# A change to a kernel

A Trainium2 kernel in Tile. Each change is traced through the code before it is run; then its result is given, and at the end why.

## The inputs

From the reference program:

~~~python
D_MODEL = 2048
BATCH = 1
SEQ = 256
DEPTH = 1
D_MIX = D_MODEL
A_HEADS = 4
A_HEAD_DIM = 128
A_VDIM = 2 * A_HEAD_DIM
A_WIDTH = A_HEADS * A_VDIM
Q_BLOCK = 128
M_HEADS = 4
M_QK_DIM = 128
M_VDIM = 256
M_WIDTH = M_HEADS * M_VDIM
M_CHUNK = 128
CONV_K = 4
GATE_CAP = 15.0
D_FF = 256 * ((8 * D_MODEL // 3 + 255) // 256)
EPS = 1e-6
SPLIT_SIZES = [
    A_HEADS * 2 * A_HEAD_DIM,
    A_HEADS * 2 * A_HEAD_DIM,
    A_WIDTH,
    M_HEADS * M_QK_DIM,
    M_HEADS * M_QK_DIM,
    M_WIDTH,
    M_WIDTH,
    M_HEADS,
    M_HEADS,
]
N_IN = sum(SPLIT_SIZES)
kernel_name = 'hymba_style_diffattn_mlstm_macaron'
_drawn_inputs = setup_inputs
def setup_inputs(seed: int = 0) -> dict:
    key = jax.random.key(seed)
    ks = jax.random.split(key, 24)
    f32 = jnp.float32
    def nrm(k, shape, scale):
        return jax.random.normal(k, shape, f32) * scale
    def gain(k, shape):
        return 1.0 + 0.02 * jax.random.normal(k, shape, f32)
    f_bias = jnp.linspace(3.0, 6.0, M_HEADS, dtype=f32)[None, :] + nrm(ks[13], (DEPTH, M_HEADS), 0.1)
    return {
        'x': nrm(ks[0], (BATCH, SEQ, D_MODEL), 1.0),
        'ffn1_norm': gain(ks[1], (DEPTH, D_MODEL)),
        'ffn1_w_gate': nrm(ks[2], (DEPTH, D_MODEL, D_FF), D_MODEL ** -0.5),
        'ffn1_w_up': nrm(ks[3], (DEPTH, D_MODEL, D_FF), D_MODEL ** -0.5),
        'ffn1_w_down': nrm(ks[4], (DEPTH, D_FF, D_MODEL), D_FF ** -0.5),
        'mix_norm': gain(ks[5], (DEPTH, D_MODEL)),
        'w_in': nrm(ks[6], (DEPTH, D_MODEL, N_IN), D_MODEL ** -0.5),
        'lam_q1': nrm(ks[7], (DEPTH, A_HEAD_DIM), 0.1),
        'lam_k1': nrm(ks[8], (DEPTH, A_HEAD_DIM), 0.1),
        'lam_q2': nrm(ks[9], (DEPTH, A_HEAD_DIM), 0.1),
        'lam_k2': nrm(ks[10], (DEPTH, A_HEAD_DIM), 0.1),
        'attn_head_norm': gain(ks[11], (DEPTH, A_HEADS, A_VDIM)),
        'conv_w': nrm(ks[12], (DEPTH, CONV_K, 1, 2 * M_HEADS * M_QK_DIM), CONV_K ** -0.5),
        'conv_b': nrm(ks[14], (DEPTH, 2 * M_HEADS * M_QK_DIM), 0.01),
        'b_igate': nrm(ks[15], (DEPTH, M_HEADS), 0.1),
        'b_fgate': f_bias,
        'mlstm_head_norm': gain(ks[16], (DEPTH, M_HEADS, M_VDIM)),
        'w_out': nrm(ks[17], (DEPTH, D_MIX, D_MODEL), D_MIX ** -0.5),
        'ffn2_norm': gain(ks[18], (DEPTH, D_MODEL)),
        'ffn2_w_gate': nrm(ks[19], (DEPTH, D_MODEL, D_FF), D_MODEL ** -0.5),
        'ffn2_w_up': nrm(ks[20], (DEPTH, D_MODEL, D_FF), D_MODEL ** -0.5),
        'ffn2_w_down': nrm(ks[21], (DEPTH, D_FF, D_MODEL), D_FF ** -0.5),
        'final_norm': gain(ks[22], (D_MODEL,)),
    }
def setup_inputs(seed=0):
    import zlib
    import numpy as np
    out = dict(_drawn_inputs(seed))
    spreads = {}
    factors = {'ffn1_norm': 5.133,
     'mix_norm': 2.869,
     'lam_k1': 3.802,
     'lam_q2': 3.709,
     'attn_head_norm': 142.518,
     'conv_b': 64.0,
     'b_igate': 200.0,
     'mlstm_head_norm': 188.994,
     'ffn2_norm': 28.343,
     'final_norm': 22.564}
    for name, (base, spread) in spreads.items():
        noise = np.random.default_rng([zlib.crc32(name.encode()), seed]).standard_normal(out[name].shape)
        drawn = base * np.exp(spread * noise) if base else spread * noise
        out[name] = __import__('jax').numpy.asarray(drawn.astype(out[name].dtype))
    for name, factor in factors.items():
        out[name] = (out[name] * factor).astype(out[name].dtype)
    return out
~~~

## The kernel

This version passes the check below.

~~~python
import math
from contextlib import ExitStack
import concourse.bass as bass
import concourse.tile as tile
from concourse import mybir
from concourse._compat import with_exitstack
F32 = mybir.dt.float32
F32R = mybir.dt.float32r
BF16 = mybir.dt.bfloat16
AF = mybir.ActivationFunctionType
ALU = mybir.AluOpType
AX = mybir.AxisListType
PSUM = bass.MemoryType.PSUM
P = 128
D = 2048
S = 256
NT = S // P
KD = D // P
F = 5632
KF = F // P
CW = 512
NH = 4
DK = 128
VD = 256
EPS = 1e-6
CAP = 15.0
LAM_INIT = 0.8 - 0.6 * math.exp(0.0)
NEG = -1.0e30
UK = 2
AHEAD = 400
WARM = 8
G_FFN1, G_MIX, G_FFN2, G_CW, G_CB, G_ATT, G_ML = 0, 16, 32, 48, 80, 88, 96
N_PAR = 104
@with_exitstack
def tile_trunk_layer(ctx: ExitStack, tc: tile.TileContext, x, xt, par, bias_if, lamv, fnorm,
                     wg1, wu1, wd1, wqk0, wqk1, wqk2, win, wout, wg2, wu2, wd2, out):
    nc = tc.nc
    const = ctx.enter_context(tc.tile_pool(name="const", bufs=1))
    big = ctx.enter_context(tc.tile_pool(name="big", bufs=1))
    hidp = ctx.enter_context(tc.tile_pool(name="hidp", bufs=22))
    wr = ctx.enter_context(tc.tile_pool(name="wr", bufs=5))
    wsp = ctx.enter_context(tc.tile_pool(name="wsp", bufs=3))
    work = ctx.enter_context(tc.tile_pool(name="work", bufs=2))
    small = ctx.enter_context(tc.tile_pool(name="small", bufs=2))
    ps_acc = ctx.enter_context(tc.tile_pool(name="ps_acc", bufs=4, space=PSUM))
    ps_tr = ctx.enter_context(tc.tile_pool(name="ps_tr", bufs=2, space=PSUM))
    ps_mx = ctx.enter_context(tc.tile_pool(name="ps_mx", bufs=2, space=PSUM))
    wqk = [wqk0, wqk1, wqk2]
    uid = [0]
    def nm(s):
        uid[0] += 1
        return f"{s}_{uid[0]}"
    prm = const.tile([P, N_PAR], F32, name="prm")
    nc.scalar.dma_start(prm, par)
    zeros = const.tile([P, CW], BF16, name="zeros")
    nc.vector.memset(zeros, 0.0)
    nc.scalar.copy(zeros[0:1, 0:1], zeros[0:1, 1:2])
    warm = ps_tr.tile([P, CW], F32, tag="tr", name="warm")
    for _ in range(WARM):
        nc.tensor.matmul(warm, zeros[:, 0:P], zeros, start=True, stop=True)
    ident = const.tile([P, P], F32, name="ident")
    nc.gpsimd.memset(ident, 0.0)
    nc.gpsimd.affine_select(out=ident, in_=ident, compare_op=ALU.not_equal, fill=1.0, base=0,
                            pattern=[[-1, P]], channel_multiplier=1)
    ones = const.tile([P, P], F32, name="ones")
    nc.gpsimd.memset(ones, 1.0)
    upper = const.tile([P, P], F32, name="upper")
    nc.gpsimd.affine_select(out=upper, in_=ones, compare_op=ALU.is_ge, fill=0.0, base=0,
                            pattern=[[1, P]], channel_multiplier=-1)
    mhalf = const.tile([P, 8], F32, name="mhalf")
    nc.gpsimd.memset(mhalf, -0.5)
    ident_b = const.tile([P, P], BF16, name="ident_b")
    nc.vector.tensor_copy(ident_b, ident)
    mask_qk = const.tile([P, P], BF16, name="mask_qk")
    nc.gpsimd.memset(mask_qk, 0.0)
    nc.gpsimd.affine_select(out=mask_qk, in_=mask_qk, compare_op=ALU.is_ge, fill=NEG, base=0,
                            pattern=[[-1, P]], channel_multiplier=1)
    mask_kq = const.tile([P, P], BF16, name="mask_kq")
    nc.gpsimd.memset(mask_kq, 0.0)
    nc.gpsimd.affine_select(out=mask_kq, in_=mask_kq, compare_op=ALU.is_ge, fill=NEG, base=0,
                            pattern=[[1, P]], channel_multiplier=-1)
    nsel = const.tile([NH, NH, P], F32, name="nsel")
    nc.vector.tensor_scalar(nsel, ident[0:NH, 0:NH].unsqueeze(2).to_broadcast([NH, NH, P]),
                            -1.0, None, op0=ALU.mult)
    xres = big.tile([P, NT, D], F32, name="xres")
    def split_gain(src, gcol, hi, lo):
        nc.scalar.activation(hi, src, AF.Copy, scale=prm[:, gcol:gcol + 1])
        nc.vector.scalar_tensor_tensor(lo, src, prm[:, gcol:gcol + 1], hi.bitcast(F32),
                                       op0=ALU.mult, op1=ALU.subtract)
    def split(src, hi, lo):
        nc.scalar.copy(hi, src)
        nc.vector.tensor_tensor(out=lo, in0=src, in1=hi.bitcast(F32), op=ALU.subtract)
    def pair_tiles(pool, tag, shape):
        return (pool.tile(shape, F32R, tag=tag + "h", name=nm(tag + "h")),
                pool.tile(shape, F32R, tag=tag + "l", name=nm(tag + "l")))
    def load_w(src, pieces=1):
        uk, n = src.shape[1], src.shape[2]
        raw = wr.tile([P, uk, n], F32, tag="raw", name=nm("raw"))
        hi = wsp.tile([P, uk, n], F32R, tag="wh", name=nm("wh"))
        lo = wsp.tile([P, uk, n], F32R, tag="wl", name=nm("wl"))
        with tc.high_priority(offset=AHEAD):
            step = uk // pieces
            for t in range(0, uk, step):
                nc.sync.dma_start(raw[:, t:t + step, :], src[:, t:t + step, :])
            for t in range(0, uk, step):
                split(raw[:, t:t + step, :], hi[:, t:t + step, :], lo[:, t:t + step, :])
        return hi, lo
    def mm3(acc, lh, ll, rh, rl, first, last):
        nc.tensor.matmul(acc, lh, rh, start=first, stop=False)
        nc.tensor.matmul(acc, lh, rl, start=False, stop=False)
        nc.tensor.matmul(acc, ll, rh, start=False, stop=last)
    def linear(xp, w, nk, between=None, last_units=1, ahead=None):
        n = w.shape[3]
        accs = [ps_acc.tile([P, CW], F32, tag="acc", name=nm("acc"))[:, 0:n] for _ in range(NT)]
        def products(hb, u, rh, rl):
            sl = slice(hb * P, (hb + 1) * P)
            for t in range(UK):
                k = u * UK + t
                xh, xl = xp[k // 4]
                mm3(accs[hb], xh[:, k % 4, sl], xl[:, k % 4, sl], rh[:, t, :], rl[:, t, :],
                    k == 0, k == nk - 1)
        nu = nk // UK
        tail = []
        for u in range(nu):
            if between is not None and u == between[0]:
                between[1]()
            if ahead is not None:
                ahead(u)
            rh, rl = load_w(w[u], UK if ahead is not None and u == 0 else 1)
            products(0, u, rh, rl)
            if u < nu - last_units:
                products(1, u, rh, rl)
            else:
                tail.append((u, rh, rl))
        for t in tail:
            products(1, *t)
        return accs
    def rsq(ssum, n, div, name):
        v = small.tile([P, n], F32, tag="rsq_v", name=nm("rsqv"))
        nc.vector.tensor_scalar(v, ssum, 1.0 / div, EPS, op0=ALU.mult, op1=ALU.add)
        r = small.tile([P, n], F32, tag=name, name=nm(name))
        nc.gpsimd.tensor_tensor(out=r, in0=v, in1=mhalf[:, 0:n], op=ALU.pow)
        return r
    def square_sum(src, acc, scale=1.0):
        j = work.tile([P, CW], F32, tag="junk", name=nm("junk"), bufs=1)
        nc.scalar.activation(j[:, 0:src.shape[-1]], src, AF.Square, scale=scale, accum_out=acc)
    def finish_norm(parts):
        tot = small.tile([P, NT], F32, tag="tot", name=nm("tot"))
        nc.vector.tensor_reduce(out=tot, in_=parts, axis=AX.X, op=ALU.add)
        return rsq(tot, NT, float(D), "rstd")
    def chunk_to_xt(c, gbase, xp):
        hi, lo = pair_tiles(big, f"xt{c}", [P, 4, S])
        xp[c] = (hi, lo)
        for j in range(0, 4, 2):
            tr = ps_tr.tile([P, 2, S], F32, tag="tr", name=nm("tr"))
            for i in range(2):
                for hb in range(NT):
                    nc.tensor.transpose(tr[:, i, hb * P:(hb + 1) * P],
                                        xres[:, hb, c * CW + (j + i) * P:c * CW + (j + i + 1) * P],
                                        ident)
            for i in range(2):
                split_gain(tr[:, i, :], gbase + 4 * c + j + i, hi[:, j + i, :], lo[:, j + i, :])
    def residual(accs, c, scale, parts):
        for hb in range(NT):
            xs = xres[:, hb, c * CW:(c + 1) * CW]
            nc.vector.scalar_tensor_tensor(xs, accs[hb], scale, xs, op0=ALU.mult, op1=ALU.add)
            square_sum(xs, parts[:, hb, c:c + 1])
    def swiglu(xp, rstd, wg, wu, wd, first_between=None, ahead=None):
        hid = []
        for c in range(F // CW):
            ag = linear(xp, wg[c], KD, first_between if c == 0 else None,
                        ahead=ahead if c == 0 else None)
            r = rstd()
            sg = []
            for hb in range(NT):
                s = work.tile([P, CW], F32, tag="sg", name=nm("sg"))
                nc.scalar.activation(s, ag[hb], AF.Silu, scale=r[:, hb:hb + 1])
                sg.append(s)
            au = linear(xp, wu[c], KD)
            hs = []
            for hb in range(NT):
                h = work.tile([P, CW], F32, tag="hidv", name=nm("hidv"))
                nc.vector.scalar_tensor_tensor(h, au[hb], r[:, hb:hb + 1], sg[hb],
                                               op0=ALU.mult, op1=ALU.mult)
                hs.append(h)
            hi = hidp.tile([P, 4, S], F32R, tag="hid", name=nm("hidh"))
            lo = hidp.tile([P, 4, S], F32R, tag="hid", name=nm("hidl"))
            for j in range(0, 4, 2):
                tr = ps_tr.tile([P, 2, S], F32, tag="tr", name=nm("tr"))
                for i in range(2):
                    for hb in range(NT):
                        nc.tensor.transpose(tr[:, i, hb * P:(hb + 1) * P],
                                            hs[hb][:, (j + i) * P:(j + i + 1) * P], ident)
                split(tr, hi[:, j:j + 2, :], lo[:, j:j + 2, :])
            hid.append((hi, lo))
        return hid
    xp1 = {}
    def load_xt(u):
        k = u * UK
        c, o = k // 4, k % 4
        if o == 0:
            xp1[c] = pair_tiles(big, f"xt{c}", [P, 4, S])
        hi, lo = xp1[c]
        raw = hidp.tile([P, UK, S], F32, tag="hid", name=nm("xraw"))
        with tc.high_priority(offset=AHEAD):
            nc.sync.dma_start(raw, xt[:, k:k + UK, :])
            for t in range(UK):
                split_gain(raw[:, t, :], G_FFN1 + k + t, hi[:, o + t, :], lo[:, o + t, :])
        if u == KD // UK - 1:
            for hb in range(NT):
                nc.sync.dma_start(xres[:, hb, :], x[hb * P:(hb + 1) * P, :])
    parts1 = small.tile([P, NT, 4], F32, tag="parts", name="parts1")
    r1 = {}
    def rstd1():
        if not r1:
            for hb in range(NT):
                for c in range(4):
                    square_sum(xres[:, hb, c * CW:(c + 1) * CW], parts1[:, hb, c:c + 1])
            r1[0] = finish_norm(parts1)
        return r1[0]
    hid = swiglu(xp1, rstd1, wg1, wu1, wd1, ahead=load_xt)
    def mixt(shape, dt=F32, name="mx"):
        return hidp.tile(shape, dt, tag="hid", name=nm(name))
    bif = const.tile([P, 8], F32, name="bif")
    nc.scalar.dma_start(bif, bias_if.partition_broadcast(P))
    lv = mixt([P, 4, P], name="lv")
    nc.scalar.dma_start(lv, lamv.partition_broadcast(P))
    nc.vector.tensor_tensor(out=lv[:, 0:2, :], in0=lv[:, 0:2, :], in1=lv[:, 2:4, :], op=ALU.mult)
    lsum = const.tile([P, 2], F32, name="lsum")
    nc.vector.tensor_reduce(out=lsum, in_=lv[:, 0:2, :], axis=AX.X, op=ALU.add)
    lexp = const.tile([P, 2], F32, name="lexp")
    nc.scalar.activation(lexp, lsum, AF.Exp)
    nlam = const.tile([P, 1], F32, name="nlam")
    nc.vector.tensor_tensor(out=nlam, in0=lexp[:, 1:2], in1=lexp[:, 0:1], op=ALU.subtract)
    nc.vector.tensor_scalar(nlam, nlam, -LAM_INIT, None, op0=ALU.add)
    gatt = const.tile([P, 8], F32, name="gatt")
    nc.vector.tensor_scalar(gatt, prm[:, G_ATT:G_ATT + 8], 1.0 - LAM_INIT, None, op0=ALU.mult)
    parts2 = small.tile([P, NT, 4], F32, tag="parts", name="parts2")
    xp2 = {}
    for c in range(4):
        accs = linear(hid, wd1[c], KF)
        residual(accs, c, 0.5, parts2)
        if c < 3:
            chunk_to_xt(c, G_MIX, xp2)
    rm = {}
    def rstd2():
        if not rm:
            rm[0] = finish_norm(parts2)
        return rm[0]
    def evac(accs, dst):
        r = rstd2()
        for hb in range(NT):
            nc.scalar.activation(dst[hb], accs[hb], AF.Copy, scale=r[:, hb:hb + 1])
    def col_transposes(srcs, nct):
        t = mixt([P, nct, S], name="colT")
        for j in range(0, nct, 2):
            tr = ps_tr.tile([P, 2, S], F32, tag="tr", name=nm("tr"))
            for i in range(2):
                for hb in range(NT):
                    nc.tensor.transpose(tr[:, i, hb * P:(hb + 1) * P],
                                        srcs[hb][:, (j + i) * P:(j + i + 1) * P], ident)
            nc.scalar.copy(t[:, j:j + 2, :], tr)
        return t
    def proj_T(c):
        accs = linear(xp2, win[c], KD)
        t = mixt([P, NT, CW], name="pj")
        evac(accs, [t[:, hb, :] for hb in range(NT)])
        return col_transposes([t[:, hb, :] for hb in range(NT)], 4)
    def conv_silu(src, i0):
        acc = mixt([P, NH, S], name="cv")
        for h in range(NH):
            i = i0 + h
            w = lambda j: prm[:, G_CW + j * 8 + i:G_CW + j * 8 + i + 1]
            a = acc[:, h, :]
            nc.vector.tensor_scalar(a, src[:, h, :], w(3), prm[:, G_CB + i:G_CB + i + 1],
                                    op0=ALU.mult, op1=ALU.add)
            for d in (1, 2, 3):
                nc.vector.scalar_tensor_tensor(a[:, d:], src[:, h, :S - d], w(3 - d), a[:, d:],
                                               op0=ALU.mult, op1=ALU.add)
        o = mixt([P, NH, S], name="cvs")
        nc.scalar.activation(o, acc, AF.Silu)
        return o
    mT = [mixt([P, NH, S], name="mT") for _ in range(2)]
    gp = const.tile([P, NT, 8], F32, name="gp")
    done = 0
    for c, w in enumerate(wqk):
        accs = linear(xp2, w, KD, (6, lambda: chunk_to_xt(3, G_MIX, xp2)) if c == 0 else None)
        off = 8 if c == 0 else 0
        nct = (w.shape[3] - off) // P
        r = rstd2()
        if c == 0:
            for hb in range(NT):
                nc.vector.scalar_tensor_tensor(gp[:, hb, :], accs[hb][:, 0:8], r[:, hb:hb + 1], bif,
                                               op0=ALU.mult, op1=ALU.add)
        t = mixt([P, NT, CW], name="pj")
        evac([a[:, off:] for a in accs], [t[:, hb, 0:nct * P] for hb in range(NT)])
        for j in range(nct):
            i = done + j
            tr = ps_tr.tile([P, S], F32, tag="tr", name=nm("tr"))
            for hb in range(NT):
                nc.tensor.transpose(tr[:, hb * P:(hb + 1) * P], t[:, hb, j * P:(j + 1) * P], ident)
            nc.scalar.copy(mT[i // NH][:, i % NH, :], tr)
        done += nct
    mq = conv_silu(mT[0], 0)
    mk = conv_silu(mT[1], 4)
    def ct(shape, name):
        return const.tile(shape, F32, name=name)
    gt = ct([P, NT, 8], "gt")
    nc.scalar.activation(gt, gp, AF.Tanh, scale=1.0 / CAP)
    ig = ct([P, NT, NH], "ig")
    nc.vector.tensor_scalar(ig, gt[:, :, 0:NH], CAP, None, op0=ALU.mult)
    fg = ct([P, NT, NH], "fg")
    nc.vector.tensor_scalar(fg, gt[:, :, NH:8], CAP, None, op0=ALU.mult)
    fa = ct([P, NT, NH], "fa")
    nc.vector.scalar_tensor_tensor(fa, fg, -1.0, fg, op0=ALU.mult, op1=ALU.max)
    fu = ct([P, NT, NH], "fu")
    nc.scalar.activation(fu, fa, AF.Exp, scale=-1.0)
    fd = ct([P, NT, NH], "fd")
    nc.vector.tensor_scalar(fd, fu, 2.0, None, op0=ALU.add)
    nc.vector.reciprocal(fd, fd)
    fs = ct([P, NT, NH], "fs")
    nc.vector.tensor_tensor(out=fs, in0=fu, in1=fd, op=ALU.mult)
    fs2 = ct([P, NT, NH], "fs2")
    nc.vector.tensor_tensor(out=fs2, in0=fs, in1=fs, op=ALU.mult)
    fq = ct([P, NT, NH], "fq")
    nc.vector.tensor_scalar(fq, fs2, 1.0 / 17.0, None, op0=ALU.mult)
    for n in (15, 13, 11, 9, 7, 5, 3):
        nc.vector.scalar_tensor_tensor(fq, fq, 1.0 / n, fs2, op0=ALU.add, op1=ALU.mult)
    nc.vector.scalar_tensor_tensor(fq, fq, 1.0, fs, op0=ALU.add, op1=ALU.mult)
    lf = ct([P, NT, NH], "lf")
    nc.vector.tensor_scalar(lf, fg, 0.0, None, op0=ALU.min)
    nc.vector.scalar_tensor_tensor(lf, fq, -2.0, lf, op0=ALU.mult, op1=ALU.add)
    mb = ps_mx.tile([P, CW], F32, tag="mx", name="mb")
    lf8 = lf.rearrange("p a b -> p (a b)")
    nc.tensor.matmul(mb[:, 0:8], upper, lf8, start=True, stop=True)
    nc.tensor.matmul(mb[:, 8:16], ones, lf8, start=True, stop=True)
    nc.tensor.matmul(mb[0:NH, 16:17], lf[:, 0, :], ones[:, 0:1], start=True, stop=True)
    bcol = ct([P, 20], "bcol")
    nc.vector.tensor_copy(bcol[:, 0:16], mb[:, 0:16])
    blast = ct([NH, 1], "blast")
    nc.vector.tensor_copy(blast, mb[0:NH, 16:17])
    gcol = ct([P, NT, NH], "gcol")
    nc.vector.tensor_tensor(out=gcol, in0=ig, in1=bcol[:, 0:8].rearrange("p (a b) -> p a b", a=NT),
                            op=ALU.subtract)
    gx = ct([P, NH], "gx")
    nc.vector.tensor_tensor(out=gx, in0=gcol[:, 0, :], in1=bcol[:, 8:12], op=ALU.add)
    mg = ps_mx.tile([P, CW], F32, tag="mx", name="mg")
    for hb in range(NT):
        nc.tensor.transpose(mg[0:NH, hb * P:(hb + 1) * P], gcol[:, hb, :], ident)
    sc = [ct([NH, NT, 64 + P], f"scan{i}") for i in range(2)]
    for b in sc:
        nc.gpsimd.memset(b[:, :, 0:64], NEG)
    nc.vector.tensor_copy(sc[0][:, :, 64:], mg[0:NH, 0:S].rearrange("p (a b) -> p a b", a=NT))
    cur = 0
    for d in (1, 2, 4, 8, 16, 32, 64):
        nc.vector.tensor_tensor(out=sc[1 - cur][:, :, 64:], in0=sc[cur][:, :, 64:],
                                in1=sc[cur][:, :, 64 - d:64 + P - d], op=ALU.max)
        cur = 1 - cur
    smax = sc[cur]
    mrow = ct([NH, S], "mrow")
    nc.vector.tensor_scalar(mrow[:, 0:P], smax[:, 0, 64:], 0.0, None, op0=ALU.max)
    m1 = ct([NH, 1], "m1")
    nc.vector.tensor_tensor(out=m1, in0=mrow[:, P - 1:P], in1=blast, op=ALU.add)
    nc.vector.tensor_scalar(mrow[:, P:S], smax[:, 1, 64:], m1, None, op0=ALU.max)
    mm = ps_mx.tile([P, CW], F32, tag="mx", name="mmc")
    for hb in range(NT):
        nc.tensor.transpose(mm[:, hb * NH:(hb + 1) * NH], mrow[:, hb * P:(hb + 1) * P],
                            ident[0:NH, 0:NH])
    mcol = ct([P, 8], "mcol")
    nc.vector.tensor_tensor(out=mcol, in0=mm[:, 0:8], in1=bcol[:, 0:8], op=ALU.add)
    enm = ct([P, 8], "enm")
    nc.scalar.activation(enm, mcol, AF.Exp, scale=-1.0)
    sws = []
    for h in range(NH):
        rr = ps_mx.tile([P, CW], F32, tag="mx", name=nm("rr"))
        nc.tensor.matmul(rr[:, 0:S], nsel[:, h, :], mrow, start=True, stop=False)
        nc.tensor.matmul(rr[:, 0:P], ident_b, mask_kq, start=False, stop=True)
        nc.tensor.matmul(rr[:, S:S + P], nsel[:, h, :], mrow[:, P:S], start=True, stop=False)
        nc.tensor.matmul(rr[:, S:S + P], ident_b, mask_kq, start=False, stop=True)
        e = mixt([P, 3 * P], name="dec")
        nc.scalar.activation(e[:, 0:P], rr[:, 0:P], AF.Exp, bias=gcol[:, 0, h:h + 1])
        nc.scalar.activation(e[:, P:S], rr[:, P:S], AF.Exp, bias=gx[:, h:h + 1])
        nc.scalar.activation(e[:, S:S + P], rr[:, S:S + P], AF.Exp, bias=gcol[:, 1, h:h + 1])
        st = ps_mx.tile([P, CW], F32, tag="mx", name=nm("st"))
        nc.tensor.matmul(st[:, 0:S], mk[:, h, 0:P], mq[:, h, :], start=True, stop=True)
        nc.tensor.matmul(st[:, S:S + P], mk[:, h, P:S], mq[:, h, P:S], start=True, stop=True)
        nc.vector.scalar_tensor_tensor(e, st[:, 0:3 * P], DK ** -0.5, e, op0=ALU.mult, op1=ALU.mult)
        sws.append(e)
    def proj_tok(c0):
        ts = [mixt([P, 2, CW], name="pt") for _ in range(NT)]
        for j in range(2):
            accs = linear(xp2, win[c0 + j], KD)
            evac(accs, [ts[hb][:, j, :] for hb in range(NT)])
        return [t.rearrange("p a b -> p (a b)") for t in ts]
    mv = proj_tok(0)
    den8 = ct([P, NT, NH], "den8")
    hms = [mixt([P, NH, VD], name="hm") for _ in range(NT)]
    for h in range(NH):
        for hb in range(NT):
            ps = ps_mx.tile([P, CW], F32, tag="mx", name=nm("num"))
            if hb == 0:
                ops = [(sws[h][:, 0:P], mv[0])]
            else:
                ops = [(sws[h][:, P:S], mv[0]), (sws[h][:, S:S + P], mv[1])]
            for n, (l, v) in enumerate(ops):
                nc.tensor.matmul(ps[:, 0:VD], l, v[:, h * VD:(h + 1) * VD], start=n == 0,
                                 stop=n == len(ops) - 1)
            for n, (l, v) in enumerate(ops):
                nc.tensor.matmul(ps[:, VD:VD + 1], l, ones[:, 0:1], start=n == 0,
                                 stop=n == len(ops) - 1)
            nc.vector.tensor_copy(hms[hb][:, h, :], ps[:, 0:VD])
            nc.vector.tensor_copy(den8[:, hb, h:h + 1], ps[:, VD:VD + 1])
    dd = ct([P, 8], "dd")
    den8f = den8.rearrange("p a b -> p (a b)")
    nc.vector.scalar_tensor_tensor(dd, den8f, -1.0, den8f, op0=ALU.mult, op1=ALU.max)
    nc.vector.tensor_tensor(out=dd, in0=dd, in1=enm, op=ALU.max)
    nc.vector.reciprocal(dd, dd)
    ssm = ct([P, 8], "ssm")
    for hb in range(NT):
        for h in range(NH):
            i = hb * NH + h
            square_sum(hms[hb][:, h, :], ssm[:, i:i + 1], scale=dd[:, i:i + 1])
    rmh = rsq(ssm, 8, float(VD), "rmh")
    fm = ct([P, 8], "fm")
    nc.vector.tensor_tensor(out=fm, in0=rmh, in1=dd, op=ALU.mult)
    qT, kT = [], []
    for g in range(2):
        qT.append(proj_T(2 + g))
        kT.append(proj_T(4 + g))
    sca = DK ** -0.5
    wts = []
    for h in range(NH):
        q, k, o = qT[h // 2], kT[h // 2], 2 * (h % 2)
        mx = small.tile([P, 4], F32, tag="amx", name=nm("amx"))
        sm = small.tile([P, 4], F32, tag="asm", name=nm("asm"))
        e = mixt([P, 2, 3 * P], name="aexp")
        for hb in range(NT):
            n = (hb + 1) * P
            ps = ps_mx.tile([P, 2, S], F32, tag="mx", name=nm("sc"))
            for c in range(2):
                nc.tensor.matmul(ps[:, c, 0:n], q[:, o + c, hb * P:(hb + 1) * P], k[:, o + c, 0:n],
                                 start=True, stop=False)
                nc.tensor.matmul(ps[:, c, n - P:n], ident_b, mask_qk, start=False, stop=True)
            m = mx[:, 2 * hb:2 * hb + 2]
            nc.vector.tensor_reduce(out=m, in_=ps[:, :, 0:n], axis=AX.X, op=ALU.max)
            nc.vector.tensor_scalar(m, m, -sca, None, op0=ALU.mult)
            for c in range(2):
                nc.scalar.activation(e[:, c, hb * P:hb * P + n], ps[:, c, 0:n], AF.Exp, scale=sca,
                                     bias=mx[:, 2 * hb + c:2 * hb + c + 1],
                                     accum_out=sm[:, 2 * hb + c:2 * hb + c + 1])
        nc.vector.reciprocal(sm, sm)
        w = mixt([P, 3 * P], name="aw")
        for hb in range(NT):
            n = (hb + 1) * P
            nl = small.tile([P, 1], F32, tag="nl", name=nm("nl"))
            nc.vector.tensor_tensor(out=nl, in0=sm[:, 2 * hb + 1:2 * hb + 2], in1=nlam, op=ALU.mult)
            sl = slice(hb * P, hb * P + n)
            nc.vector.tensor_scalar(w[:, sl], e[:, 1, sl], nl, None, op0=ALU.mult)
            nc.vector.scalar_tensor_tensor(w[:, sl], e[:, 0, sl], sm[:, 2 * hb:2 * hb + 1], w[:, sl],
                                           op0=ALU.mult, op1=ALU.add)
        tr = ps_tr.tile([P, CW], F32, tag="tr", name=nm("tr"))
        for b in range(3):
            nc.tensor.transpose(tr[:, b * P:(b + 1) * P], w[:, b * P:(b + 1) * P], ident)
        wt = mixt([P, 3 * P], name="awT")
        nc.vector.tensor_copy(wt, tr[:, 0:3 * P])
        wts.append(wt)
    yT = []
    def y_tiles():
        yT.append((mixt([P, 4, S], F32R, "yh"), mixt([P, 4, S], F32R, "yl")))
        return yT[-1]
    def y_transposes(halves, kt, gain):
        hi, lo = yT[kt // 4]
        tr = ps_tr.tile([P, 2, S], F32, tag="tr", name=nm("tr"))
        for i in range(2):
            for hb in range(NT):
                nc.tensor.transpose(tr[:, i, hb * P:(hb + 1) * P], halves[hb][:, i * P:(i + 1) * P],
                                    ident)
        for i in range(2):
            j = (kt + i) % 4
            g = gain[:, (kt + i) % 8:(kt + i) % 8 + 1]
            nc.scalar.activation(hi[:, j, :], tr[:, i, :], AF.Copy, scale=g)
            nc.vector.scalar_tensor_tensor(lo[:, j, :], tr[:, i, :], g, hi[:, j, :].bitcast(F32),
                                           op0=ALU.mult, op1=ALU.subtract)
    av = proj_tok(6)
    for h in range(NH):
        if h % 2 == 0:
            y_tiles()
        ps = ps_mx.tile([P, NT, VD], F32, tag="mx", name=nm("av"))
        vs = [v[:, h * VD:(h + 1) * VD] for v in av]
        nc.tensor.matmul(ps[:, 0, :], wts[h][:, 0:P], vs[0], start=True, stop=True)
        nc.tensor.matmul(ps[:, 1, :], wts[h][:, P:S], vs[0], start=True, stop=False)
        nc.tensor.matmul(ps[:, 1, :], wts[h][:, S:S + P], vs[1], start=False, stop=True)
        ss = small.tile([P, NT], F32, tag="ssa", name=nm("ssa"))
        for hb in range(NT):
            square_sum(ps[:, hb, :], ss[:, hb:hb + 1])
        ra = rsq(ss, NT, float(VD), "ra")
        y = mixt([P, NT, VD], name="ya")
        for hb in range(NT):
            nc.vector.tensor_scalar(y[:, hb, :], ps[:, hb, :], ra[:, hb:hb + 1], None, op0=ALU.mult)
        y_transposes([y[:, hb, :] for hb in range(NT)], 2 * h, gatt)
    r = rstd2()
    for j in range(2):
        accs = linear(xp2, win[8 + j], KD)
        y_tiles()
        sg = mixt([P, NT, CW], name="og")
        for hb in range(NT):
            nc.scalar.activation(sg[:, hb, :], accs[hb], AF.Sigmoid, scale=r[:, hb:hb + 1])
        for i in range(2):
            h = 2 * j + i
            y = mixt([P, NT, VD], name="yb")
            for hb in range(NT):
                n = hb * NH + h
                nc.vector.scalar_tensor_tensor(y[:, hb, :], hms[hb][:, h, :], fm[:, n:n + 1],
                                               sg[:, hb, i * VD:(i + 1) * VD],
                                               op0=ALU.mult, op1=ALU.mult)
            y_transposes([y[:, hb, :] for hb in range(NT)], 8 + 2 * h, prm[:, G_ML:G_ML + 8])
    parts3 = small.tile([P, NT, 4], F32, tag="parts", name="parts3")
    xp3 = {}
    for c in range(4):
        accs = linear(yT, wout[c], KD)
        residual(accs, c, 1.0, parts3)
        if c < 3:
            chunk_to_xt(c, G_FFN2, xp3)
    r3 = {}
    def rstd3():
        if not r3:
            r3[0] = finish_norm(parts3)
        return r3[0]
    hid = swiglu(xp3, rstd3, wg2, wu2, wd2, first_between=(6, lambda: chunk_to_xt(3, G_FFN2, xp3)))
    fn = [big.tile([P, 2, CW], F32, tag=f"xt{i}h", name=f"fn{i}") for i in range(2)]
    for i in range(2):
        nc.scalar.dma_start(fn[i], fnorm[i * 1024:(i + 1) * 1024].partition_broadcast(P))
    parts4 = [small.tile([P, 4], F32, tag=f"parts4{hb}", name=f"parts4{hb}") for hb in range(NT)]
    def store(hb):
        tot = small.tile([P, 1], F32, tag="tot4", name=nm("tot"))
        nc.vector.tensor_reduce(out=tot, in_=parts4[hb], axis=AX.X, op=ALU.add)
        r = rsq(tot, 1, float(D), "rstd4")
        for c in (0, 3, 1, 2):
            xs = xres[:, hb, c * CW:(c + 1) * CW]
            if c == 0 or c == 2:
                nc.scalar.activation(xs, xs, AF.Copy, scale=r)
            elif c == 1:
                nc.vector.tensor_scalar(xs, xs, r, None, op0=ALU.mult)
            else:
                nc.vector.scalar_tensor_tensor(xs, xs, r, fn[1][:, 1, :], op0=ALU.mult, op1=ALU.mult)
            (nc.sync if c % 2 else nc.scalar).dma_start(out[hb * P:(hb + 1) * P, c * CW:(c + 1) * CW], xs)
    for c in range(4):
        accs = linear(hid, wd2[c], KF, last_units=3 if c == 3 else 1)
        for hb in range(NT):
            xs = xres[:, hb, c * CW:(c + 1) * CW]
            nc.vector.scalar_tensor_tensor(xs, accs[hb], 0.5, xs, op0=ALU.mult, op1=ALU.add)
            square_sum(xs, parts4[hb][:, c:c + 1])
            if c < 3:
                nc.vector.tensor_tensor(out=xs, in0=xs, in1=fn[c // 2][:, c % 2, :], op=ALU.mult)
            else:
                store(hb)
def kernel(**inputs):
    import numpy as np
    import concourse.bacc as bacc
    from concourse.bass_utils import run_bass_kernel_spmd
    a = {k: np.asarray(v) for k, v in inputs.items()}
    def chunks(w, cw=CW):
        k, n = w.shape
        return np.ascontiguousarray(
            w.reshape(k // (UK * P), UK, P, n // cw, cw).transpose(3, 0, 2, 1, 4))
    x = np.ascontiguousarray(a["x"][0])
    win = a["w_in"][0]
    rows = [a["ffn1_norm"][0].reshape(16, P), a["mix_norm"][0].reshape(16, P),
            a["ffn2_norm"][0].reshape(16, P), a["conv_w"][0].reshape(32, P),
            a["conv_b"][0].reshape(8, P), a["attn_head_norm"][0].reshape(8, P),
            a["mlstm_head_norm"][0].reshape(8, P)]
    arrays = {
        "x": x,
        "xt": np.ascontiguousarray(x.reshape(S, KD, P).transpose(2, 1, 0)),
        "par": np.ascontiguousarray(np.concatenate(rows, axis=0).T),
        "bias_if": np.concatenate([a["b_igate"][0], a["b_fgate"][0]]),
        "lamv": np.concatenate([a["lam_q1"][0], a["lam_q2"][0], a["lam_k1"][0], a["lam_k2"][0]]),
        "fnorm": np.ascontiguousarray(a["final_norm"]),
        "wg1": chunks(a["ffn1_w_gate"][0]),
        "wu1": chunks(a["ffn1_w_up"][0]),
        "wd1": chunks(a["ffn1_w_down"][0]),
        "wqk0": chunks(np.concatenate([win[:, 6144:], win[:, 3072:3456]], axis=1), 392)[0],
        "wqk1": chunks(win[:, 3456:3840], 384)[0],
        "wqk2": chunks(win[:, 3840:4096], 256)[0],
        "win": chunks(np.concatenate([win[:, 4096:5120], win[:, 0:3072], win[:, 5120:6144]], axis=1)),
        "wout": chunks(a["w_out"][0]),
        "wg2": chunks(a["ffn2_w_gate"][0]),
        "wu2": chunks(a["ffn2_w_up"][0]),
        "wd2": chunks(a["ffn2_w_down"][0]),
    }
    nc = bacc.Bacc("TRN2", target_bir_lowering=False, num_devices=1)
    feed, args = {}, []
    for name, v in arrays.items():
        feed[f"in_{name}_dram"] = v
        args.append(nc.dram_tensor(f"in_{name}_dram", v.shape, mybir.dt.from_np(v.dtype),
                                   kind="ExternalInput").ap())
    args.append(nc.dram_tensor("out_0_dram", (S, D), F32, kind="ExternalOutput").ap())
    with tile.TileContext(nc) as tc:
        tile_trunk_layer(tc, *args)
    r = run_bass_kernel_spmd(nc, [feed], core_ids=[0])
    return r.results[0]["out_0_dram"].reshape(1, S, D)
~~~

## The check

Each version is built for the chip and then run in the instruction-level simulator with its race detector on. The run must end, and the outputs must be finite and agree with the reference within bounds. A version can fail by a data race, a semaphore race, a deadlock, NaN or inf, wrong values, a read of memory that it has not written, or a refusal by the build. The simulator fills memory that was never written with NaN and refuses most reads of bytes that still belong to an earlier tile. Tile gives a tile its slot at its first write; tiles of one tag take their slots in the order in which the code first writes them, while other ready work may be reordered; a deadlock over slots is found when the kernel is built. The race detector takes semaphore waits and drains, with what follows from them, as order. Queue order serves between TensorE's matmuls and transposes, except in the row-tile case below; on another engine it does not order a compute instruction's write after an earlier compute instruction's read, whatever the distance. It also counts as data races, when nothing orders them, two engines on one PSUM bank and 32-partition quadrant, reads included; two matmuls from different row tiles of one tiling mode into one bank and quadrant; and two Pool instructions in which different Q7 cores both read or both write the same 16 partitions, the cores being counted from each operand's start partition. A wait on an engine's compute instruction covers its earlier compute instructions. Most reads of SBUF or PSUM bytes last written under another tensor's name are refused, padding included.

## Change 1, to the kernel above

~~~diff
--- before.py
+++ after.py
@@ -109,7 +109,7 @@
         nc.tensor.matmul(acc, lh, rh, start=first, stop=False)
         nc.tensor.matmul(acc, lh, rl, start=False, stop=False)
         nc.tensor.matmul(acc, ll, rh, start=False, stop=last)
-    def linear(xp, w, nk, between=None, last_units=1, ahead=None):
+    def linear(xp, w, nk, between=None, last_units=1, ahead=None, first_pieces=1):
         n = w.shape[3]
         accs = [ps_acc.tile([P, CW], F32, tag="acc", name=nm("acc"))[:, 0:n] for _ in range(NT)]
         def products(hb, u, rh, rl):
@@ -126,7 +126,7 @@
                 between[1]()
             if ahead is not None:
                 ahead(u)
-            rh, rl = load_w(w[u], UK if ahead is not None and u == 0 else 1)
+            rh, rl = load_w(w[u], first_pieces if u == 0 else 1)
             products(0, u, rh, rl)
             if u < nu - last_units:
                 products(1, u, rh, rl)
@@ -165,18 +165,19 @@
             xs = xres[:, hb, c * CW:(c + 1) * CW]
             nc.vector.scalar_tensor_tensor(xs, accs[hb], scale, xs, op0=ALU.mult, op1=ALU.add)
             square_sum(xs, parts[:, hb, c:c + 1])
-    def swiglu(xp, rstd, wg, wu, wd, first_between=None, ahead=None):
+    def swiglu(xp, rstd, wg, wu, wd, first_between=None, ahead=(None, None)):
         hid = []
         for c in range(F // CW):
             ag = linear(xp, wg[c], KD, first_between if c == 0 else None,
-                        ahead=ahead if c == 0 else None)
+                        ahead=ahead[0] if c == 0 else None,
+                        first_pieces=UK if c == 0 and ahead[0] is not None else 1)
             r = rstd()
             sg = []
             for hb in range(NT):
                 s = work.tile([P, CW], F32, tag="sg", name=nm("sg"))
                 nc.scalar.activation(s, ag[hb], AF.Silu, scale=r[:, hb:hb + 1])
                 sg.append(s)
-            au = linear(xp, wu[c], KD)
+            au = linear(xp, wu[c], KD, ahead=ahead[1] if c == 0 else None)
             hs = []
             for hb in range(NT):
                 h = work.tile([P, CW], F32, tag="hidv", name=nm("hidv"))
@@ -206,8 +207,10 @@
             nc.sync.dma_start(raw, xt[:, k:k + UK, :])
             for t in range(UK):
                 split_gain(raw[:, t, :], G_FFN1 + k + t, hi[:, o + t, :], lo[:, o + t, :])
-        if u == KD // UK - 1:
-            for hb in range(NT):
+    def load_x(u):
+        if u in (1, 3):
+            hb = u // 2
+            with tc.high_priority(offset=AHEAD):
                 nc.sync.dma_start(xres[:, hb, :], x[hb * P:(hb + 1) * P, :])
     parts1 = small.tile([P, NT, 4], F32, tag="parts", name="parts1")
     r1 = {}
@@ -218,7 +221,7 @@
                     square_sum(xres[:, hb, c * CW:(c + 1) * CW], parts1[:, hb, c:c + 1])
             r1[0] = finish_norm(parts1)
         return r1[0]
-    hid = swiglu(xp1, rstd1, wg1, wu1, wd1, ahead=load_xt)
+    hid = swiglu(xp1, rstd1, wg1, wu1, wd1, ahead=(load_xt, load_x))
     def mixt(shape, dt=F32, name="mx"):
         return hidp.tile(shape, dt, tag="hid", name=nm(name))
     bif = const.tile([P, 8], F32, name="bif")
~~~

### Trace

1. The diff, hunk by hunk.
- Hunk 1: `linear` gains `first_pieces=1`. No buffer is touched.
- Hunk 2: `load_w(w[u], first_pieces if u == 0 else 1)` replaces the test on `ahead`. It touches the split of the loads into `raw` (tag "raw", 5 slots) and `wh`/`wl` (3 slots each).
- Hunk 3: `swiglu` takes `ahead` as a pair. The first member goes to the gate `linear` at c = 0, with `first_pieces=UK` when it is not None. The second goes to the up `linear` at c = 0.
- Hunk 4: the `xres` loads leave `load_xt` (where they ran at u = 7) for a new `load_x(u)`, which acts at u = 1 and u = 3 under `tc.high_priority(offset=AHEAD)`. It touches `xres` [128, 2, 2048] and the sync queue.
- Hunk 5: the first `swiglu` call passes `ahead=(load_xt, load_x)`.

2. Does the new `first_pieces` change any load? In the first `swiglu`, c = 0, gate: `ahead[0]` is `load_xt`, so `first_pieces` is UK = 2. At u = 0, `load_w` has uk = 2, pieces = 2, step = 1, giving two DMAs of `raw[:, t:t+1, :]` and two splits. That is what the old expression gave. For u = 1 to 7 the value is 1 and step is 2, as before. The up `linear` at c = 0 now has an `ahead` but leaves `first_pieces` at 1, so its u = 0 load is whole. Every element of `raw`, `hi` and `lo` is written in both forms. This closes on `for t in range(0, uk, step)`.

3. Do the other callers survive the tuple default? The second `swiglu` call passes `first_between` only, so `ahead` is (None, None): `ahead[0] is not None` is false, `first_pieces` is 1, and `ahead[1]` is None. In `linear`, `if ahead is not None` skips the call. The other `linear` callers use the keyword default None. No indexing of None occurs.

4. Do the indices of `load_x` cover `xres`? nu = KD // UK = 16 // 2 = 8, so u runs 0 to 7. At u = 1, hb = 1 // 2 = 0; at u = 3, hb = 3 // 2 = 1. Both halves are loaded once, `xres[:, 0, :]` from rows 0 to 127 and `xres[:, 1, :]` from rows 128 to 255. The shapes are [128, 2048] on both sides, F32 to F32, so no cast is asked of the sync queue. The coverage is complete, and the place in the program is new.

5. Does `load_xt` still write what the gate products read? At u = 0: k = 0, c = 0, o = 0, and `xp1[0]` is made; the raw DMA fills two k-blocks, and `split_gain` writes `hi[:, 0]` and `hi[:, 1]`. At u = 1: k = 2, o = 2, and blocks 2 and 3 are written. At u = 7: k = 14, c = 3, o = 2, and the last pair is written. `products` reads `xp[k // 4]` after `ahead(u)`. This part did not move. In the up `linear`, `ahead` is `load_x`, which leaves `xp1` alone, so the four pairs stay as the gate pass left them.

6. Who reads `xres` first, and who has written it by then? The order of calls in `swiglu` at c = 0 is:
- `ag = linear(xp, wg[c], KD, ..., ahead=ahead[0] ...)`, which runs `load_xt` for u = 0 to 7. With the removed lines gone, none of these touches `xres`.
- `r = rstd()`, which is `rstd1()`. `r1` is empty, so `if not r1:` is taken, and `square_sum(xres[:, hb, c * CW:(c + 1) * CW], parts1[:, hb, c:c + 1])` is traced eight times, hb 0 to 1 and c 0 to 3.
- the two Silu activations with `scale=r[:, hb:hb + 1]`.
- `au = linear(xp, wu[c], KD, ahead=ahead[1] if c == 0 else None)`, where `load_x(1)` and `load_x(3)` first trace the DMAs into `xres`.

The eight reads of `xres` therefore stand before both of these writes in the program.

7. Is there an earlier writer of `xres`? It is made by `xres = big.tile([P, NT, D], F32, name="xres")` with no memset. Before the first `rstd()` the code writes the constants, `zeros`, `warm`, `raw`, `wh`, `wl`, the `xt` pairs and the accumulators. `chunk_to_xt` and `residual` come only after the first `swiglu`. No line fills `xres`.

8. Can `tc.high_priority(offset=AHEAD)` lift the DMA ahead of those reads? Priority orders ready instructions. The DMA at u = 1 writes the bytes that the earlier-traced `square_sum` reads, so the tracked write-after-read dependence keeps the DMA after the ScalarE Square. The offset of 400 does not turn a read that precedes a write in the program into a read that follows it. The dependence fixes the wrong order, and no race arises from it.

9. Could caching save the value? `rstd1` stores `r1[0] = finish_norm(parts1)` on its first call and returns it later, so the sums are never taken again after the load. Had the bytes been readable, `parts1`, `tot` and `rstd` would be built from unwritten contents, and the Silu scale with them. As the simulator fills unwritten memory with NaN, the first `AF.Square` over `xres[:, 0, 0:512]` already meets it.

10. In what form is it met? `xres` has no write before its first access, and a tile gets its slot at its first write. The first access is thus a read of a tile with neither contents nor a slot. The cause in each form is a read of memory never written. A deadlock at build would need the reader to wait for a slot that only the later DMA would give; the printed lines do not show that this is how the builder treats such a reader, so it remains a lesser possibility. A NaN result is the downstream form of the same read.

11. Remaining places, briefly. `hidp` counts are unchanged: eight raw tiles in the gate pass, none added by `load_x`. The `residual` reads of `xres` come much later, after both DMAs, and the tracked dependence orders them. PSUM tags and banks are untouched.

12. Weighing. The tuple, the pieces and the half indices all close. The moved load does not: `r = rstd()` sits between the gate and the up `linear`, and the first writes of `xres` are now inside the latter. The read of unwritten `xres` by `square_sum` is certain on every schedule and precedes any numerical comparison. The forecast is a failure by a read of never-written memory, with a slot deadlock or NaN as less likely labels for the same fault.

Verdict before the run: it reads memory that it has not written, or goes out of bounds (chance of passing: 2 in 100).

### Result

The version read memory that it had not written, or went out of bounds.

~~~text
RuntimeError: Attempt to read data for sbuf tensor xres_124 (id: 16) accessed memory that's uninitialized
~~~

## Trying a fix

Step 6 found this: `xres_124` in the message is the tile `xres`, read by `square_sum` before `load_x` fills it. A repair must trace the up `linear` before `rstd()`; swapping them in `swiglu` keeps the loads in the up pass, where the change put them.

~~~diff
--- before.py
+++ after.py
@@ -172,4 +172,5 @@
                         ahead=ahead[0] if c == 0 else None,
                         first_pieces=UK if c == 0 and ahead[0] is not None else 1)
+            au = linear(xp, wu[c], KD, ahead=ahead[1] if c == 0 else None)
             r = rstd()
             sg = []
@@ -178,5 +179,4 @@
                 nc.scalar.activation(s, ag[hb], AF.Silu, scale=r[:, hb:hb + 1])
                 sg.append(s)
-            au = linear(xp, wu[c], KD, ahead=ahead[1] if c == 0 else None)
             hs = []
             for hb in range(NT):
~~~

Both DMAs into `xres` now precede its first reads, and Tile's tracked dependence makes `square_sum` wait for them. The new risk is PSUM: `ag` and `au` are live together, two accumulators each, which exactly fills the 4 slots of `ps_acc`. The next gate pass waits only for the Silu reads, which need nothing from it, so no cycle forms. The second `swiglu` gets the same order with `xres` already written. A pass is likely. Chance of passing: 93 in 100.

The patched version passed the check.

The run confirms that tracing the up `linear` before `rstd()` removes the fault; the patched version was not run on a chip. It cures the fault: the reads now follow the writes. It moves the Silu after the up `linear` in the trace at every c. Loading `xres` late in the gate pass would also mend it, so a repair need not trace the up `linear` before `rstd()`, as the try said it must.

## Why change 1 failed

The deciding rule is that tracked dependences follow traced order, so `tc.high_priority(offset=AHEAD)` cannot make a later-traced write the source of an earlier-traced read. It comes from the way Tile records accesses. The kernel before the change was protected because `load_xt` traced both halves at u = 7, inside the gate `linear`. On a chip (not run) the Squares would sum whatever SBUF held, and `r1[0]` would carry that scale to every chunk of the first `swiglu`.

The trace in hindsight. Steps 6, 7 and 9 decided it and hold. Step 8 rested on the tracked dependence, and the result agrees with it.

Step 10 left open how the builder treats a reader of a tile without a slot. The result settles that for this version: it was built and run, and the read was refused as uninitialized, so no slot deadlock occurred. The NaN form named in steps 9 and 10 did not come first. The pass of the patched version bears out that the order of `rstd()` and the up `linear` was what mattered; the tuple, the pieces and the half indices stayed as the change had them.

To carry over. When a load is moved from one call's callback to a later call's, list every call between the two, cached closures such as `rstd()` included, and check that the first traced reader still follows the write; a priority offset does not restore that order.
